# A change to a kernel

A Trainium2 kernel in raw Bass. Each change is traced through the code before it is run; then its result is given, and at the end why.

## The inputs

From the reference program:

~~~python
D_MODEL = 1024
BATCH = 1
SEQ = 256
DEPTH = 2
GRID_W = 64
CTX_LEN = 256
N_MIXERS = 3
N_POOL_LAYERS = len(range(0, DEPTH, N_MIXERS))
N_DIFF_LAYERS = len(range(1, DEPTH, N_MIXERS))
N_NAT_LAYERS = len(range(2, DEPTH, N_MIXERS))
D_FF = ((8 * D_MODEL // 3 + 255) // 256) * 256
N_MOD = 9
POOL_WINDOWS = (2, 4, 8, 16)
POOL_GROUPS = len(POOL_WINDOWS)
POOL_GW = D_MODEL // POOL_GROUPS
DIFF_HEADS = 8
DIFF_HD = D_MODEL // DIFF_HEADS // 2
NAT_HEADS = 16
NAT_HD = D_MODEL // NAT_HEADS
NAT_WIN_ROWS = 8
NAT_WIN_COLS = 16
ROPE_THETA = 10000.0
Q_BLOCK = 128
NORM_EPS = 1e-6
HEAD_DIM = 64
N_A_LAYERS = DEPTH // 2
N_B_LAYERS = DEPTH - N_A_LAYERS
MEM_LEN = 256
MEM_HEADS = 4
MEM_W = MEM_HEADS * HEAD_DIM
RWKV_HEADS = (D_MODEL - MEM_W) // HEAD_DIM
RWKV_W = RWKV_HEADS * HEAD_DIM
DECAY_LORA = 64
AAA_LORA = 64
GATE_LORA = 128
RWKV_SHIFT_W = 3 * RWKV_W + DECAY_LORA + AAA_LORA + GATE_LORA
A_IN_W = RWKV_SHIFT_W + MEM_W
DIL_GROUP_HEADS = 4
BLOCK = 128
def setup_inputs(seed=0):
    out = dict(first_inputs(seed))
    for name, value in second_inputs(seed + 1).items():
        if name != "x":
            out[name + "_2"] = value
    return out
def setup_inputs(seed=0):
    import zlib
    import numpy as np
    out = dict(_drawn_inputs(seed))
    spreads = {}
    factors = {'ffn_pre_norm_2': 4.526,
     'mix_norm_2': 3.098,
     'ffn_post_norm_2': 5.571,
     'mem_norm_2': 8.0,
     'mem_q_norm_2': 8.0,
     'mem_k_norm_2': 8.0,
     'a_w_up_2': 4.593,
     'a_a0_2': 3.288,
     'a_kk_scale_2': 51.008,
     'a_k_a_2': 5.88,
     'a_lnx_g_2': 26.386,
     'a_lnx_b_2': 53.551,
     'b_q_norm_2': 8.0,
     'kv_norm_2': 8.0,
     'kv_k_norm_2': 8.0,
     'rel_bias_2': 12.093}
    for name, (base, spread) in spreads.items():
        noise = np.random.default_rng([zlib.crc32(name.encode()), seed]).standard_normal(out[name].shape)
        drawn = base * np.exp(spread * noise) if base else spread * noise
        out[name] = __import__('jax').numpy.asarray(drawn.astype(out[name].dtype))
    for name, factor in factors.items():
        out[name] = (out[name] * factor).astype(out[name].dtype)
    return out
~~~

## The kernel

This version passes the check below. Parts that the changes do not touch are left out, as marked.

~~~python
import math
from contextlib import ExitStack
import numpy as np
import concourse.bass as bass
from concourse import mybir
D = 1024
KT = D // 128
NX = 256
NTOK = 512
DFF = 2816
GROUPS = DFF // 256
CHUNK = 2048
SLOTS = 3
SHIFT = 8
# ... lines 15 to 20 left out
RW = 768
RT = RW // 128
# ... lines 23 to 40 left out
def constants():
# ... lines 42 to 61 left out
    inv = 10000.0 ** (-np.arange(0, 32, 2, dtype=np.float32) / np.float32(32))
# ... lines 63 to 101 left out
def bias_tables():
# ... lines 103 to 109 left out
    add = np.zeros((32, 3, 512), np.float32)
# ... lines 111 to 142 left out
FIRST = {}
# ... lines 144 to 146 left out
    FIRST[_kind, _i] = len(DONE)
# ... lines 148 to 218 left out
def build(nc, W, ADA, CB, XT, MEMT, VEC, CST, PM, BT, REL, LAM, W0B, LORA, GUP, OUT, stop=None):
    f32, f32r = mybir.dt.float32, mybir.dt.float32r
    ACT, ALU, AX = mybir.ActivationFunctionType, mybir.AluOpType, mybir.AxisListType
    add, sub, mult, amax = ALU.add, ALU.subtract, ALU.mult, ALU.max
# ... lines 223 to 230 left out
    with ExitStack() as ctx:
        def sb(name, shape, dt=f32):
            return ctx.enter_context(nc.sbuf_tensor(name, shape, dt))
        def sem(name):
            return ctx.enter_context(nc.semaphore(name))
# ... lines 236 to 240 left out
        with nc.sbuf_tensor("hh", [128, KT, NTOK], f32r) as hh, nc.sbuf_tensor("hl", [128, KT, NTOK], f32r) as hl:
            pass
        with nc.sbuf_tensor("off_h", [128, SHIFT], f32), nc.sbuf_tensor("hh2", [128, KT, NTOK], f32r) as hh2, nc.sbuf_tensor("hl2", [128, KT, NTOK], f32r) as hl2:
            pass
        big = sb("big", [128, 2 * KT * NTOK + 64])
        with nc.sbuf_tensor("ah", [128, 2, NTOK], f32r) as ah, nc.sbuf_tensor("al", [128, 2, NTOK], f32r) as al:
            pass
        with nc.sbuf_tensor("off_a", [128, SHIFT], f32), nc.sbuf_tensor("ah2", [128, 2, NTOK], f32r) as ah2, nc.sbuf_tensor("al2", [128, 2, NTOK], f32r) as al2:
            pass
        hid = sb("hid", [128, 4 * NTOK + 64])
# ... lines 251 to 263 left out
        ps_g = ctx.enter_context(nc.psum_tensor("ps_g", [128, 2, 512], f32))
        ps_u = ctx.enter_context(nc.psum_tensor("ps_u", [128, 2, 512], f32))
        ps_o = ctx.enter_context(nc.psum_tensor("ps_o", [128, 4, 512], f32))
        bias_rows = nc.dram_tensor("bias_rows", [3 * 4 * 512], f32, kind="Internal")
        def V(name, i=0, n=1):
            return vec[:, vat[name] + i:vat[name] + i + n]
        def C(name, n=128):
            return cst[:, cat[name]:cat[name] + n]
        ident, ones, blk = C("ident"), C("ones"), C("blk")
        BANK = [ps_g[:, 0, :], ps_g[:, 1, :], ps_u[:, 0, :], ps_u[:, 1, :]]
        HALVES = (slice(0, NX), slice(NX, NTOK))
# ... lines 275 to 277 left out
        mm_done = sem("mm_done")
# ... lines 279 to 283 left out
        g_act, u_mul, a_hi, a_ready = sem("g_act"), sem("u_mul"), sem("a_hi"), sem("a_ready")
# ... lines 285 to 290 left out
        y_hi, y_ready = sem("y_hi"), sem("y_ready")
# ... lines 292 to 297 left out
        hn_sq, hn_sum, hn_std, hn_inv, hn_back, hn_done = (sem(n) for n in ("hn_sq", "hn_sum", "hn_std", "hn_inv", "hn_back", "hn_done"))
        at_s, at_m, at_e, at_p = sem("at_s"), sem("at_m"), sem("at_e"), sem("at_p")
        at_b = [sem(f"at_b{i}") for i in range(4)]
        at_t, at_c, at_o, at_y = sem("at_t"), sem("at_c"), sem("at_o"), sem("at_y")
        bi_row, bi_sb, bi_dram = sem("bi_row"), sem("bi_sb"), sem("bi_dram")
# ... lines 303 to 309 stand in the diff
        def cut(tensor, first, count, pattern=None, **kw):
            v = tensor[:, first:first + count]
            return v.rearrange(pattern, **kw) if pattern else v
        pool_m = cut(scr, 0, 8 * NX, "p (g b n) -> p g b n", g=4, b=2)
        pool_z = [cut(hid, 512 * i, 512, "p (b e) -> p b e", b=2) for i in range(4)]
# ... lines 315 to 322 left out
        ROWS = [slice(row, row + 4) for row in ADA_ROWS]
        y_all = cut(tsq, 0, 2048, "p (k n) -> p k n", n=NX)
        probs = [cut(tsq, 2048 + 1024 * i, 1024) for i in range(2)]
        probs_t = [[cut(big, 768 * i, 768, "p (b n) -> p b n", n=128) for i in range(2)]] * 4
        probs_t[0] = [cut(hid, 512 * i, 512, "p (b n) -> p b n", n=128) for i in range(2)]
        rope_t = [cut(hid, 1024 + 512 * i, 512, "p (a n) -> p a n", a=2) for i in range(2)]
# ... lines 329 to 339 left out
        lower, upper = (big[:, SHIFT:SHIFT + 2 * KT * NTOK].rearrange("p (k n) -> p k n", n=NTOK)[:, :, h] for h in HALVES)
        kk, aa, bon = upper[:, 0:RT, :], upper[:, RT:2 * RT, :], lower[:, 0:RT, :]
        z_hid = cut(hid, 256, 1024, "p (a n) -> p a n", n=512)[:, :, 0:256]
        zs = [[upper[:, 12 + j, :] for j in range(3)], [upper[:, 15, :], z_hid[:, 0, :], z_hid[:, 1, :]]]
        kk_sq = x[:, 0:RT, NX:NTOK]
        sin_at = cat["sin"]
        gg = [cst[:, sin_at:sin_at + 256], cst[:, sin_at + 256:sin_at + 512], cut(tsq, 2816, 256), cut(scr, 9900, 256),
# ... lines 347 to 349 left out
        w0b = cut(hid, 1280, RW)
# ... lines 351 to 357 left out
        mp = [cut(scr, 0, 512, "p (m e n) -> p m e n", m=4, e=2),
              cst[:, cat["cos"]:cat["cos"] + 512].rearrange("p (m e n) -> p m e n", m=4, e=2)]
        xs = [cut(scr, 1024 + 1024 * j, 512, "p (m n) -> p m n", m=4) for j in range(2)]
        tx = cut(scr, 1536, 512, "p (m n) -> p m n", m=4)
        ti = cut(big, 7680 + SHIFT, 256, "p (m n) -> p m n", m=4)
        tit = [cut(hid, 0, 256, "p (m n) -> p m n", m=4), cut(scr, 8212, 256, "p (m n) -> p m n", m=4)]
# ... lines 364 to 369 stand in the diff
        ka = cut(hid, 1792, 256, "p (u n) -> p u n", u=2)
        rp = cut(rstd, 0, 256, "p (u n) -> p u n", u=2)
        st2 = cut(rstd, 256, 128, "p (c n) -> p c n", n=64)
        k_g = cut(scr, 3072, 1536, "p (k n) -> p k n", n=NX)
        v_g = cut(scr, 4608, 1536, "p (t n) -> p t n", n=RW)
        q_g = cut(scr, 6144, 1536, "p (k n) -> p k n", n=NX)
        bias = [cut(scr, at, 768, "p (g n) -> p g n", g=3) for at in (8192, 8960, 0, 768)]
        NB = len(bias)
# ... lines 378 to 380 left out
        head_rows, subln_rows = lamb[0:16, 0:NX], [lamb[32:40, 0:NX], hid[32:40, 1024:1024 + NX]]
        SUBLN_BACK = [ps_g[:, 0, :], ps_g[:, 1, :], ps_u[:, 0, :], ps_u[:, 1, :]]
        subln_sums = [ps_o[:, 2, :], ps_u[:, 1, :]]
# ... lines 384 to 391 left out
        MEM_BANKS = [ps_o[:, 3:4, :], ps_u[:, 1:2, :], ps_o[:, 2:3, :]]
        A_BANKS, Z_BANKS, G_BANKS = [BANK[0], BANK[1], ps_o[:, 2, :]], [BANK[2], BANK[3], ps_o[:, 3, :]], [BANK[0], BANK[1], BANK[2]]
        HN_MEM = [ps_o[:, 3, :], BANK[3]]
        third = lambda banks, i: banks[i // 2][:, NX * (i % 2):NX * (i % 2 + 1)]
# ... lines 396 to 428 left out
        def att_mem(l):
            units = []
            for h in range(4):
                k, r = HEADS(h)
                for tt in range(2):
                    t = slice(tt * 128, (tt + 1) * 128)
                    units.append(dict(
                        scores=[((slice(0, 128), 0, slice(0, 256)), mem_q[l][r, k, t], mem_k[r, k, :])], width=256, subs=1, nb=2,
                        rows=r, v=[mem_v[:, b, h * 64:(h + 1) * 64] for b in range(2)],
# ... lines 438 to 478 left out
        ATT = [att_diff(0), att_mem(0), att_mem(1), att_dil()]
        AT0 = [sum(len(a) for a in ATT[:i]) for i in range(5)]
# ... lines 481 to 498 left out
        def _(pool):
# ... lines 500 to 505 left out
            def ada_load(b, slot, i=None, per=0):
                at = (b - ADA_B0) * 128
                rows = ADA[at:at + 128, :] if i is None else ADA[ds(i * (per * 128) + at, 128), :]
                pool.dma_start(ada_w[:, slot, :], rows).then_inc(ad_here[slot], 16)
# ... lines 510 to 551 left out
        def _(act):
            hh, hl, ah, al = wide
            st = {"seq": 0, "k": 0, "t": 0, "h": 0, "hn": 0, "y": 0, "late": []}
            def link(ins):
                st["seq"] += 1
                ins.then_inc(act_seq, 1)
                act.wait_ge(act_seq, st["seq"])
# ... lines 559 to 780 left out
            def dilated_in():
# ... lines 782 to 788 left out
                def root(out):
                    st["hn"] += 1
                    act.wait_ge(hn_sum, st["hn"])
                    nc.scalar.activation(head_rows, BANK[2][0:16, 0:NX], ACT.Sqrt, bias=C("eps", 1)[0:16], scale=1.0 / 64).then_inc(hn_std, 1)
                for t, i in enumerate(B_Q):
                    act.wait_ge(mm_done, DONE[n - 1] + t + 1)
                    nc.scalar.activation(q_g[:, i, :] if i < 6 else mem_q[1][:, i - 6, :], q_bank(t), ACT.Copy).then_inc(o_free, 1)
# ... lines 796 to 806 left out
            def dilated_out():
                exp, copy = attention(3)
                for u in range(8):
# ... lines 810 to 812 left out
                    if u == 3:
                        act.wait_ge(at_y, AT0[3])
                        nc.scalar.activation(hh[:, 2:4, 0:NX], y_all[:, 2:4, :], ACT.Copy).then_inc(y_hi, 1)
                    if u == 6:
                        act.wait_ge(at_y, AT0[3] + 4)
                        nc.scalar.activation(hh[:, 0, 0:NX], y_all[:, 0, :], ACT.Copy).then_inc(y_hi, 1)
                copy(7)
                act.wait_ge(at_y, AT0[4])
                nc.scalar.activation(hh[:, 1, 0:NX], y_all[:, 1, :], ACT.Copy).then_inc(y_hi, 1)
# ... lines 822 to 851 left out
            nc.scalar.activation(sc[:], V("c", 0, 16), ACT.Silu).then_inc(ad_silu, 1)
            act.wait_ge(ad_silu, 1)
            nc.scalar.activation(cs[:, :, 0:2], sc[:].rearrange("p (v k) -> p k v", v=2), ACT.Copy).then_inc(ad_hi, 1)
# ... lines 855 to 862 left out
            def pool_copy(u):
                act.wait_ge(pl_mm, u + 1)
                if u >= 4:
                    act.wait_ge(mm_done, DONE[FIRST["pool", 0] - 1] + 2 * ((u - 4) // 2) + 2)
                nc.scalar.activation(pool_z[u % 4], pool_bank(u), ACT.Copy).then_inc(pl_copied, 1)
# ... lines 868 to 883 left out
            hh, hl, ah, al = narrow
# ... lines 885 to 897 left out
            def decays(i):
# ... lines 899 to 902 left out
                nc.scalar.activation(dinc.rearrange("p (u n) -> p u n", u=2), cum[:, :, 0, :], ACT.Exp, scale=-c0)
                nc.scalar.activation(dexc.rearrange("p (u n) -> p u n", u=2), cum[:, :, 1, :], ACT.Exp, scale=-c0)
                nc.scalar.activation(dinv.rearrange("p (u n) -> p u n", u=2), cum[:, :, 0, :], ACT.Exp, scale=c0).then_inc(rw["dec"], 1)
            def token_major(i):
                act.wait_ge(rw["tp"], i + 1)
                if i == 0:
                    act.wait_ge(at_o, AT0[2])
                if i == 1:
                    act.wait_ge(rw["bon"], 1)
                nc.scalar.activation(tmaj[i % 2][:, 0:2], FREE[1].rearrange("p (e u n) -> p e u n", e=2, u=2), ACT.Copy)
                nc.scalar.activation(tmaj[i % 2][:, 2, :, :], FREE[4][:, 0:256].rearrange("p (u n) -> p u n", u=2), ACT.Copy)
                al_ = FREE[4][:, 256:512].rearrange("p (u q n) -> p q u n", u=2, q=2)
                nc.scalar.activation(xs[i % 2][:, :, 0:64].rearrange("p (q u) n -> p q u n", q=2), al_, ACT.Copy).then_inc(rw["tm"], 1)
            def mv_out(i):
                act.wait_ge(rw["mv"], i + 1)
                nc.scalar.activation(xs[i % 2][:, :, 64:128], FREE[4][:, 0:256].rearrange(quarters, m=4), ACT.Copy).then_inc(rw["mvx"], 1)
            def tx_out(i):
                act.wait_ge(rw["tx"], i + 1)
                nc.scalar.activation(tx, FREE[0].rearrange(quarters, m=4), ACT.Copy).then_inc(rw["txs"], 1)
            recurrent_in()
# ... lines 923 to 929 stand in the diff
                    decays(i + 1)
                if i + 1 < RT:
# ... lines 932 to 944 stand in the diff
            memory_squares(1)
            norm(lambda d: x[:, d, :], NX, None, "split", after(FIRST["kv", 0]), FIRST["kv", 0])
            memory_std(1)
            n = FIRST["kv", 0]
            for c in range(6):
                split_hi(n + c + SLOTS)
                if c in (0, 1):
                    norm(lambda d: x[:, d, :], NX, None, "split", None, FIRST["kv", 0], again=True, o=NX, rows=range(4 * c, 4 * c + 4))
                if c == 3:
                    head_norm()
            nc.scalar.activation(cols[:, 61:62], C("eps", 1), ACT.Silu)
# ... lines 956 to 962 left out
            late_norm(7, lambda d: V("ffn_post_norm_2", KT + d), after(FIRST["ffn", 7]), FIRST["b_out", 0] - 1, NX)
            ffn(7, NX)
        @block.vector
        def _(dve):
            hh, hl, ah, al = wide
            st = {"seq": 0, "k": 0, "t": 0, "hi": 0, "h": 0, "hn": 0, "y": 0, "back": 0, "col": 0, "wide": 0, "late": []}
            stt, tt_, ts_ = nc.vector.scalar_tensor_tensor, nc.vector.tensor_tensor, nc.vector.tensor_scalar
            def link(ins):
                st["seq"] += 1
                ins.then_inc(dve_seq, 1)
                dve.wait_ge(dve_seq, st["seq"])
            def split_lo(n, i=None, per=SLOTS):
# ... lines 975 to 977 left out
                tt_(wlo[:, n % SLOTS, :], wraw[:, n % SLOTS, :], whi[:, n % SLOTS, :].bitcast(f32), sub).then_inc(w_lo, 1)
            def memory_factor(l):
                dve.wait_ge(me_std, l + 1)
                nc.vector.reciprocal(rstd[:, NX:NTOK], rstd[:, NX:NTOK]).then_inc(me_inv, 1)
            def memory_norm(l):
                dve.wait_ge(me_inv, l + 1)
                dve.wait_ge(h_ready, st["h"])
                for d in range(KT + 3):
                    if d < KT:
                        stt(mem_t[d], mem_x[:, d, :], V("mem_norm_2", KT * l + d), rstd[:, NX:NTOK], mult, mult).then_inc(me_t, 1)
                    if d >= 3:
                        dve.wait_ge(me_hi, l * KT + d - 2)
                        tt_(hl[:, d - 3, MEM_HALF[l]], mem_t[d - 3], hh[:, d - 3, MEM_HALF[l]].bitcast(f32), sub).then_inc(me_ready, 1)
            def norm(src, N, A, B, mode, part=None, again=False, early=False, lag=1, o=0, rows=range(KT)):
# ... lines 992 to 998 left out
                def factor(half):
                    dve.wait_ge(nm_std, k + 1)
                    nc.vector.reciprocal(rstd[:, half], rstd[:, half]).then_inc(nm_rstd, 1)
                if by_half:
                    st["wide"] += 1
                    dve.wait_ge(nm_std0, st["wide"])
                    nc.vector.reciprocal(rstd[:, HALVES[0]], rstd[:, HALVES[0]]).then_inc(nm_rstd0, 1)
# ... lines 1006 to 1016 left out
                def scaled(d, j):
# ... lines 1018 to 1021 left out
                    stt(dst, src(d)[:, HALVES[j]], A(d, j), rstd[:, HALVES[j]], mult, mult).then_inc(nm_t, 1)
                    st["t"] += 1
                def rest(d, j):
# ... lines 1025 to 1030 left out
                    if B is None:
                        tt_(hl[:, d, at], t, up, sub).then_inc(h_ready, 1)
                    else:
                        stt(hl[:, d, at], t, B(d, j), up, add, sub).then_inc(h_ready, 1)
# ... lines 1035 to 1043 left out
            def late_low(g, d, o):
# ... lines 1045 to 1047 left out
                stt(hl[:, d, o:o + NX], x[:, d, 0:NX], g(d, 0), hh[:, d, o:o + NX].bitcast(f32), mult, sub).then_inc(h_ready, 1)
            def late_norm(g, first, o):
# ... lines 1050 to 1056 left out
                nc.vector.reciprocal(rstd[:, 0:NX], rstd[:, 0:NX]).then_inc(nm_rstd, 1)
                dve.wait_ge(nm_rstd, k + 1)
            def out_tiles(n):
                for q in range(DONE[n] - (DONE[n - 1])):
                    dve.wait_ge(mm_done, DONE[n - 1] + q + 1)
# ... lines 1062 to 1066 left out
            def ffn(f, N, gate, then=None):
# ... lines 1068 to 1073 left out
                def scale_gate(done, group):
                    dve.wait_ge(mm_done, done)
                    dve.wait_ge(g_act, group)
                    tt_(gate_scaled, ps_g[:, :, 0:NX], factor, mult).then_inc(g_scaled, 1)
                def scale_silu(group):
                    dve.wait_ge(g_act, group + 1)
# ... lines 1080 to 1145 left out
            def ada_out(n, c):
                rows = ada_rows[ROWS[c % 3], 256 * (c // 3):256 * (c // 3 + 1)]
                dve.wait_ge(mm_done, DONE[n])
                nc.vector.tensor_copy(rows, ps_o[0:4, TILE0[n] % BANKS, 0:256]).then_inc(o_free, 1)
            def ada_part(e):
# ... lines 1151 to 1161 left out
                l, first, last = ((0, 0, 1), (0, 1, 3), (1, 0, 1), (1, 1, 3))[e]
# ... lines 1163 to 1205 left out
                dve.wait_ge(o_free, freed(st["tiles"]))
# ... lines 1207 to 1347 left out
            def subln_scale(b):
                dve.wait_ge(sl_back, b + 1)
                y2 = tsq[:, 512 * b:512 * (b + 1)]
                stt(y2, y2, subln_gain, SUBLN_BACK[b], mult, mult).then_inc(sl_y, 1)
            def subln_lo(b):
                st["y"] += 1
                dve.wait_ge(y_hi, st["y"])
                tt_(hl[:, 2 * b:2 * b + 2, 0:NX], y_all[:, 2 * b:2 * b + 2, :], hh[:, 2 * b:2 * b + 2, 0:NX].bitcast(f32), sub).then_inc(y_ready, 1)
# ... lines 1356 to 1369 left out
            tt_(cs[:, :, 2:4], sc[:].rearrange("p (v k) -> p k v", v=2), cs[:, :, 0:2].bitcast(f32), sub).then_inc(ad_lo, 1)
# ... lines 1371 to 1395 left out
            hh, hl, ah, al = narrow
# ... lines 1397 to 1415 left out
            def recurrent_step(t):
                if t == 2:
                    st["tiles"] = TILE0[FIRST["a_in", 0]] + 2
# ... lines 1419 to 1429 left out
                if t == 10:
                    dve.wait_ge(rw["std"], 1)
                    link(ts_(head_rows, head_rows, 1e-12, None, amax))
                    nc.vector.reciprocal(head_rows, head_rows).then_inc(rw["inv"], 1)
                if t == 11:
                    dve.wait_ge(rw["a_act"], RT)
# ... lines 1436 to 1439 left out
                if t == 12:
# ... lines 1441 to 1446 left out
                    tt_(zs[1][2], Z_BANKS[2][:, 256:512], w0b[:, 512:768], add).then_inc(rw["zb"], 1)
                if t == 13:
                    for b in range(3):
                        dve.wait_ge(rw["back"], b + 1)
# ... lines 1451 to 1461 left out
            def features(i):
# ... lines 1463 to 1466 left out
                stt(a[:, :, 0, :], two(kk[:, i, :]), -1.0, two(dexc), mult, mult)
# ... lines 1468 to 1473 left out
            for t, i in enumerate(A_IN):
# ... lines 1475 to 1478 left out
                if t >= 2:
                    dve.wait_ge(o_free, freed(TILE0[n0] + t + 1))
                    stt(proj[:, i, 1:257], moved[:, (t - 2) % 5, 0:256], V("a_shift_mu_2", i), proj[:, i, 1:257], mult, add).then_inc(rw["shift"], 1)
                if 13 <= t < 21:
                    maximum(t - 13)
                if 15 <= t:
                    result(t - 15)
                recurrent_step(t)
                if t % 2 and t < 13:
# ... lines 1488 to 1494 stand in the diff
                dve.wait_ge(rw[which], 2 * i + q + 1)
                tt_(buf[i % 2][:, 2 * q:2 * q + 2], bank[:, 0:256].rearrange("p (m e n) -> p m e n", m=2, e=2), over(masks, 2), mult).then_inc(rw[done], 1)
            def start_transposed(i):
                dve.wait_ge(rw["lpm"], 2 * i + 2)
                link(tt_(tit[i % 2], lp[i % 2][:, :, 0, :], over(C("m1t", CH), 4), mult))
                tt_(tit[i % 2], tit[i % 2], over(C("ident64", CH), 4), add).then_inc(rw["tit"], 1)
            def start_inverse(i):
                dve.wait_ge(rw["tib"], i + 1)
                for q, bank in enumerate((FREE[1], FREE[3])):
                    ins = tt_(ti[:, 2 * q:2 * q + 2, :], bank[:, 0:128].rearrange(by_unit, m=2), over(C("m1", CH), 2), mult)
                link(ins)
                tt_(ti, ti, over(C("ident64", CH), 4), add).then_inc(rw["lmask"], 1)
            def mask_p(i, l):
                dve.wait_ge(rw["p"], 5 * i + l + 1)
                tt_(pp, INV[0].rearrange(by_unit, m=4), over(C(f"m{2 << l}", CH), 4), mult).then_inc(rw["pm"], 1)
            def grow(i, l):
                dve.wait_ge(rw["t"], 5 * i + l + 1)
                if l < 4:
                    tt_(ti, ti, INV[1].rearrange(by_unit, m=4), add).then_inc(rw["ti"], 1)
                t = tit[i % 2]
                tt_(t, t, INV[2].rearrange(by_unit, m=4), add).then_inc(rw["tt"], 1)
            def readout(i):
                dve.wait_ge(rw["rp"], i + 1)
                by_chunk = "p u (c n) -> p u c n"
                tt_(rp.rearrange(by_chunk, c=2), ar[i % 2][:, :, 1, :].rearrange(by_chunk, c=2),
                    ps_o[:, 2:4, 0:128].rearrange("p c (u n) -> p u c n", u=2), add).then_inc(rw["rps"], 1)
            def transitions(i):
                dve.wait_ge(rw["gz"], i + 1)
                nc.vector.tensor_copy(y_all[:, i, :].rearrange("p (u c n) -> p c u n", u=2, c=2),
                                      ps_u[:, :, 384:512].rearrange("p c (u n) -> p c u n", u=2)).then_inc(rw["y_in"], 1)
                for c in (1, 2):
                    tt_(gi[:, c - 1, :], FREE[2 + c % 2][:, 64 * (c // 2):64 * (c // 2) + 64], C("ident64", 64), add)
                for c in range(3):
                    ins = ts_(zd[:, c, :], FREE[2 + c % 2][:, 128 + 64 * (c // 2):192 + 64 * (c // 2)], ends[:, i % 3, c:c + 1], None, mult)
                ins.then_inc(rw["gzs"], 1)
            def state(i, c):
                dve.wait_ge(rw["gzs"], i + 1)
                dve.wait_ge(rw["s"], 2 * i + c + 1)
                stt(st2[:, c, :], FREE[3][:, 256 + 64 * c:320 + 64 * c], ends[:, i % 3, c + 1:c + 2], zd[:, c + 1, :], mult, add).then_inc(rw["ss2"], 1)
            def output(i):
                dve.wait_ge(rw["y_in"], i + 1)
                dve.wait_ge(rw["y"], i + 1)
                y = y_all[:, i, CH:NX]
                tt_(y, y, FREE[2][:, CH:NX], add).then_inc(rw["yout"], 1)
# ... lines 1539 to 1544 stand in the diff
            for q, b in enumerate((4, 0)):
                pairs(0, q, "mp", mp, FREE[b], "mpm")
            start_transposed(0)
            start_inverse(0)
            for i in range(RT + 1):
# ... lines 1550 to 1561 stand in the diff
                    grow(i, 1)
                if post:
                    transitions(i - 1)
                if inv:
                    mask_p(i, 2)
                if i == 0:
# ... lines 1568 to 1573 stand in the diff
                    split_lo(FIRST_AFTER["a_in", 0] - 1 + SLOTS)
                if post:
                    state(i - 1, 1)
                if pre:
# ... lines 1578 to 1583 stand in the diff
                    grow(i, 3)
                if post:
                    output(i - 1)
                if pre:
# ... lines 1588 to 1629 stand in the diff
                    late_low(gain("ffn_post_norm_2", 0), q, NX)
            chunks_out("a_out", 0, take_a, late=1)
            late_norm(gain("ffn_post_norm_2", 0), 2, NX)
            ffn(5, NX, half)
            dve.wait_ge(bi_row, 1)
            for g in range(3):
                tt_(rowb[:, 512 * g:512 * (g + 1)], BANK[1 + g][0:4, :], bt[0:4, 1536 + 512 * g:2048 + 512 * g], add).then_inc(bi_sb, 1)
            norm(xs_, NX, gain("kv_norm_2"), None, "split")
            def take_kv(c, q, tile):
# ... lines 1639 to 1642 left out
                if q == 1:
                    if c in (0, 1):
                        norm(xs_, NX, gain("ffn_pre_norm_2", 1), None, "split", again=True, o=NX, rows=range(4 * c, 4 * c + 4))
                    if c == 2:
                        head_squares((k_g, V("kv_k_norm_2")))
                    elif c == 3:
                        head_factors()
                    elif c == 4:
                        head_scale((k_g, V("kv_k_norm_2")))
            dve.wait_ge(bi_dram, 16)
            st["tiles"] = TILE0[FIRST["kv", 0] + 3]
# ... lines 1654 to 1659 left out
            def dilated_in():
                maximum, normalise, result = attention(2)
                n, B0 = FIRST["b_q", 0], TILE0[FIRST["b_q", 0]]
                squares = hid[:, 0:1536].rearrange("p (k n) -> p k n", n=NX)
# ... lines 1664 to 1675 left out
                tt_(squares[:, 2:4, :], mem_q[1], mem_q[1], mult).then_inc(hn_sq, 1)
# ... lines 1677 to 1686 left out
                tt_(squares[:, 0:5:2, :], q_g[:, 0:5:2, :], q_g[:, 0:5:2, :], mult).then_inc(q_sq, 1)
# ... lines 1688 to 1690 left out
                tt_(squares[:, 1:6:2, :], q_g[:, 1:6:2, :], q_g[:, 1:6:2, :], mult).then_inc(q_sq, 1)
# ... lines 1692 to 1698 left out
            def dilated_out():
# ... lines 1700 to 1702 left out
                def low(k):
                    st["y"] += 1
                    dve.wait_ge(y_hi, st["y"])
                    tt_(hl[:, k, 0:NX], y_all[:, k, :], hh[:, k, 0:NX].bitcast(f32), sub).then_inc(y_ready, 1)
# ... lines 1707 to 1726 left out
                for c in range(2):
                    for j in range(4):
                        dve.wait_ge(mm_done, DONE[n + c - 1] + j + 1)
# ... lines 1730 to 1740 left out
        def _(pe):
            hh, hl, ah, al = wide
            st = {"k": 0, "h": 0, "hn": 0, "y": 0, "sums": 0}
            mm = nc.tensor.matmul
            def chunk(n, i=None, per=SLOTS):
                pe.wait_ge(w_lo, n + 1 if i is None else i * per + (n + 1))
                return n % SLOTS
            def weights(s, cols_):
                return (whi[:, s, :].rearrange("p (k n) -> p k n", n=cols_), wlo[:, s, :].rearrange("p (k n) -> p k n", n=cols_))
            def mm3(out, a, b, first, last):
                mm(out, a[1], b[0], start=first, stop=False)
                mm(out, a[0], b[1], start=False, stop=False)
                return mm(out, a[0], b[0], start=False, stop=last)
            def keep_clock(n, bank):
                for _ in range(n):
                    mm(bank, ones, cst[:, 0:bank.shape[-1]], start=True, stop=True)
# ... lines 1757 to 1786 left out
            def tile(n, q):
                T = TILE0[n] + q
                pe.wait_ge(o_free, T + 1)
                return ps_o[:, T % 4, :]
# ... lines 1791 to 1824 left out
            def ffn(f, N, o=0):
                n0, g0 = FIRST["ffn", f], f * GROUPS
                per, _, tiles, n_up, n_down, n_last = ffn_pass(f)
# ... lines 1828 to 2129 left out
            def y_split():
                st["y"] += 1
                pe.wait_ge(y_ready, st["y"])
# ... lines 2133 to 2179 left out
            hh, hl, ah, al = narrow
# ... lines 2181 to 2199 left out
            def row_sums(out, src, done):
                for i in range(RT):
                    ins = mm(out[0:16, 0:NX], C("sel", 32)[:, 16 - 2 * i:32 - 2 * i], src(i), start=i == 0, stop=i == RT - 1)
                ins.then_inc(done, 1)
            def rows_back(banks, done):
                for i in range(RT):
                    ins = mm(third(banks, i), C("spread", 1024)[0:16, 128 * i:128 * (i + 1)], head_rows, start=True, stop=True)
                    if i % 2:
                        ins.then_inc(done, 1)
# ... lines 2209 to 2289 left out
            def to_tokens(i):
                pe.wait_ge(rw["feat"], i + 1)
                if i:
                    pe.wait_ge(rw["mvx"], i)
# ... lines 2294 to 2310 left out
            def pairs_mp(i, q):
                if q:
                    pe.wait_ge(rw["lpm"], 2 * i + 1)
# ... lines 2314 to 2316 left out
            def pairs_ti(i):
                pe.wait_ge(rw["lpm"], 2 * i + 2)
                if i >= 2:
                    pe.wait_ge(rw["ss2"], 2 * (i - 1))
# ... lines 2321 to 2325 left out
                ins.then_inc(rw["tib"], 1)
            def mix_values(i):
                pe.wait_ge(rw["mpm"], 2 * i + 2)
# ... lines 2329 to 2355 left out
            def solve(i):
                pe.wait_ge(rw["mvx"], i + 1)
                pe.wait_ge(rw["tt"], 5 * (i + 1))
                if i + 1 < RT:
                    pe.wait_ge(rw["mpm"], 2 * (i + 2))
# ... lines 2361 to 2364 left out
            def read_out(i):
                pe.wait_ge(rw["txs"], i + 1)
                if i:
                    pe.wait_ge(rw["yout"], i)
# ... lines 2369 to 2393 left out
                ins.then_inc(rw["gz"], 1)
            states = [None, zd[:, 0, :], st2[:, 0, :], st2[:, 1, :]]
            def carry(i, c):
                if c == 0:
                    pe.wait_ge(rw["gzs"], i + 1)
                else:
                    pe.wait_ge(rw["ss2"], 2 * i + 1)
# ... lines 2401 to 2403 left out
            def output(i):
                pe.wait_ge(rw["rps"], i + 1)
                pe.wait_ge(rw["ss2"], 2 * i + 2)
                for c in range(1, 4):
                    for q in range(2):
# ... lines 2409 to 2414 stand in the diff
            pairs_lp(0, 0)
            pairs_lp(0, 1)
            pairs_mp(0, 0)
            pairs_mp(0, 1)
            pe.wait_ge(at_y, AT0[2])
# ... lines 2420 to 2422 left out
            for i in range(RT + 1):
                inv, post, pre = i < RT, i > 0, i + 1 < RT
                if inv:
                    level_p(i, 0)
                if post:
# ... lines 2428 to 2433 stand in the diff
                    level_p(i, 1)
                if post:
# ... lines 2436 to 2451 stand in the diff
                    pairs_lp(i + 1, 1)
                if inv:
                    level_p(i, 3)
                if post:
                    output(i - 1)
                if pre:
                    pairs_mp(i + 1, 0)
                if inv:
                    level_t(i, 3)
                if pre:
# ... lines 2462 to 2487 stand in the diff
            pe.wait_ge(bt_in, 16)
            pe.wait_ge(rel_in, 16)
            for g in range(3):
                ins = mm(BANK[1 + g][0:4, :], rel[:, 4 * g:4 * g + 4], bt[:, 512 * g:512 * (g + 1)], start=True, stop=True)
# ... lines 2492 to 2508 left out
            project(FIRST["b_out", 0] + 1, NX, rows=4, width=512)
# ... lines 2510 to 2522 left out
~~~

## The check

Each version is built for the chip and then run in the instruction-level simulator with its race detector on. The run must end, and the outputs must be finite and agree with the reference within bounds. A version can fail by a data race, a semaphore race, a deadlock, NaN or inf, wrong values, a read of memory that it has not written, or a refusal by the build. The simulator fills memory that was never written with NaN and refuses most reads of bytes that still belong to an earlier tile.

## Change 1, to the kernel above

~~~diff
--- before.py
+++ after.py
@@ -303,7 +303,7 @@
         rw = {n: sem("rw_" + n) for n in (
             "move", "shift", "lora", "z", "zb", "zs", "a_mm", "a_act", "a_free", "g_mm", "g_act", "sq", "ss", "std", "inv", "back", "kk", "bsq", "bsum", "bout", "bon",
             "cum", "dec", "feat", "tp", "tm", "lp", "lmask", "p", "pm", "t", "ti", "tt", "tit", "mv", "mvx", "tx", "txs", "rp", "rps",
-            "lpm", "mp", "mpm", "tib", "gz", "gzs", "s", "ss2", "y", "y_in", "yout", "mean", "cen", "var", "vstd", "vinv", "vback", "fin")}
+            "lpm", "mp", "mpm", "tib", "gz", "gzs", "s", "ss2", "y", "y_in", "yout", "mean", "centred", "cen", "var", "vstd", "vinv", "vback", "fin")}
         q_sq = sem("q_sq")
         out_done = sem("out_done")
         block = ctx.enter_context(nc.Block())
@@ -364,6 +364,8 @@
         pp = cut(hid, 512, 256, "p (m n) -> p m n", m=4)
         ar = [cut(t, at, 512, "p (u e n) -> p u e n", u=2, e=2) for t, at in ((hid, 1024), (scr, 2560))]
         ends = cols[:, 24:36].rearrange("p (j c) -> p j c", j=3)
+        VAR = [BANK[0], BANK[3]]
+        Y_SQ = [lower[:, 8:10, :], lower[:, 10:12, :], hid[:, 1024:1536].rearrange("p (i n) -> p i n", n=NX)]
         INV = [ps_o[:, 0, 0:256], ps_o[:, 1, 0:256], ps_o[:, 1, 256:512]]
         FREE = [ps_o[:, 3, :], ps_g[:, 0, :], ps_u[:, 0, :], ps_u[:, 1, :], ps_g[:, 1, :]]
         be = cut(hid, 1536, 256, "p (u n) -> p u n", u=2)
@@ -923,7 +925,18 @@
             token_major(0)
             split_hi(FIRST_AFTER["a_in", 0] - 1 + SLOTS)
             mv_out(0)
+            def head_std(part):
+                act.wait_ge(rw["var"], part + 1)
+                nc.scalar.activation(head_rows, VAR[part][0:16, 0:NX], ACT.Sqrt, bias=C("lnx_eps", 1)[0:16], scale=1.0 / 64).then_inc(rw["vstd"], 1)
+            def y_high(b):
+                if b < 3:
+                    act.wait_ge(rw["fin"], b + 1)
+                nc.scalar.activation(hh[:, 2 * b:2 * b + 2, 0:NX], y_all[:, 2 * b:2 * b + 2, :], ACT.Copy).then_inc(y_hi, 1)
             for i in range(RT + 1):
+                if i == RT:
+                    act.wait_ge(at_y, AT0[2])
+                    y_high(3)
+                    head_std(0)
                 if i:
                     tx_out(i - 1)
                 if i + 1 < RT:
@@ -932,13 +945,10 @@
                     token_major(i + 1)
                 if i + 1 < RT:
                     mv_out(i + 1)
-            act.wait_ge(rw["var"], 1)
-            nc.scalar.activation(head_rows, BANK[3][0:16, 0:NX], ACT.Sqrt, bias=C("lnx_eps", 1)[0:16], scale=1.0 / 64).then_inc(rw["vstd"], 1)
-            act.wait_ge(at_y, AT0[2])
-            for b in (3, 0, 1, 2):
-                if b < 3:
-                    act.wait_ge(rw["fin"], b + 1)
-                nc.scalar.activation(hh[:, 2 * b:2 * b + 2, 0:NX], y_all[:, 2 * b:2 * b + 2, :], ACT.Copy).then_inc(y_hi, 1)
+            y_high(0)
+            head_std(1)
+            y_high(1)
+            y_high(2)
             chunks("a_out", 0, late=1)
             late_norm(5, lambda d: V("ffn_post_norm_2", d), after(FIRST["ffn", 5]), FIRST["a_out", 0] - 1, NX)
             ffn(5, NX)
@@ -1488,7 +1498,6 @@
                     split_lo(n0 + t // 2 + SLOTS)
                 if t % 2 and 13 < t < 21:
                     split_lo(n0 + t // 2 - 1 + SLOTS)
-            sq3 = hid[:, 0:1536].rearrange("p (i n) -> p i n", n=NX)
             masks = C("lp_mask").rearrange("p (e n) -> p e n", e=2)
             by_unit = "p (m n) -> p m n"
             def pairs(i, q, which, buf, bank, done):
@@ -1539,6 +1548,33 @@
             def bonus():
                 dve.wait_ge(rw["bout"], 3)
                 tt_(bon, kk_sq, v_, mult).then_inc(rw["bon"], 1)
+            y6 = y_all[:, 0:6, :]
+            def bonus_gate(i):
+                dve.wait_ge(rw["bon"], 1)
+                stt(bon[:, i, :], bon[:, i, :], V("a_lnx_b_2", i), gg[i], add, mult)
+            def centre(i):
+                dve.wait_ge(rw["mean"], i + 1)
+                stt(y6[:, i, :], third(BANK, i), -1.0 / 64, y6[:, i, :], mult, add).then_inc(rw["centred"], 1)
+            def squares(b):
+                dve.wait_ge(rw["centred"], 2 * b + 2)
+                y2 = y6[:, 2 * b:2 * b + 2, :]
+                tt_(Y_SQ[b], y2, y2, mult).then_inc(rw["cen"], 1)
+            def weigh(b):
+                for i in (2 * b, 2 * b + 1):
+                    ins = stt(y6[:, i, :], y6[:, i, :], V("a_lnx_g_2", i), gg[i], mult, mult)
+                link(ins)
+            def head_factor(part):
+                dve.wait_ge(rw["vstd"], part + 1)
+                nc.vector.reciprocal(head_rows, head_rows).then_inc(rw["vinv"], 1)
+            def finish(b):
+                dve.wait_ge(rw["vback"], b + 1)
+                y2 = y6[:, 2 * b:2 * b + 2, :]
+                link(tt_(y2, y2, BANK[b].rearrange("p (i n) -> p i n", n=NX), mult))
+                tt_(y2, y2, bon[:, 2 * b:2 * b + 2, :], add).then_inc(rw["fin"], 1)
+            def y_low(b):
+                st["y"] += 1
+                dve.wait_ge(y_hi, st["y"])
+                tt_(hl[:, 2 * b:2 * b + 2, 0:NX], y_all[:, 2 * b:2 * b + 2, :], hh[:, 2 * b:2 * b + 2, 0:NX].bitcast(f32), sub).then_inc(y_ready, 1)
             result(7)
             for q in range(2):
                 pairs(0, q, "lp", lp, FREE[q], "lpm")
@@ -1550,12 +1586,22 @@
                 inv, post, pre = i < RT, i > 0, i + 1 < RT
                 if inv:
                     mask_p(i, 0)
+                if inv and post:
+                    bonus_gate(i - 1)
+                if i == RT - 1:
+                    bonus_gate(i)
+                if inv:
                     grow(i, 0)
                     mask_p(i, 1)
                 if i == 0:
                     bonus()
+                    dve.wait_ge(rw["g_act"], RT)
                 if post:
                     readout(i - 1)
+                if i == RT - 1:
+                    centre(0)
+                if i == RT:
+                    head_factor(0)
                 if pre:
                     features(i + 1)
                 if inv:
@@ -1568,6 +1614,8 @@
                     split_lo(FIRST_AFTER["a_in", 0] - 2 + SLOTS)
                 if post:
                     state(i - 1, 0)
+                if i == RT - 1:
+                    centre(1)
                 if inv:
                     grow(i, 2)
                 if i == 0:
@@ -1578,6 +1626,10 @@
                     pairs(i + 1, 0, "lp", lp, FREE[0], "lpm")
                 if inv:
                     mask_p(i, 3)
+                if i == RT - 1:
+                    centre(2)
+                    centre(3)
+                    squares(0)
                 if pre:
                     pairs(i + 1, 1, "lp", lp, FREE[1], "lpm")
                 if inv:
@@ -1588,42 +1640,30 @@
                     pairs(i + 1, 0, "mp", mp, FREE[4], "mpm")
                 if inv:
                     mask_p(i, 4)
+                if i == RT - 1:
+                    squares(1)
                 if pre:
                     pairs(i + 1, 1, "mp", mp, FREE[0], "mpm")
                     start_inverse(i + 1)
                 if inv:
                     grow(i, 4)
+                if i == RT - 1:
+                    weigh(0)
+                    weigh(1)
+                    y_low(3)
                 if pre:
                     start_transposed(i + 1)
-            y6 = y_all[:, 0:6, :]
-            for i in range(RT):
-                ins = ts_(bon[:, i, :], bon[:, i, :], V("a_lnx_b_2", i), None, add)
-            dve.wait_ge(rw["mean"], 1)
-            for b in range(3):
-                ins = stt(y6[:, 2 * b:2 * b + 2, :], BANK[b].rearrange("p (i n) -> p i n", n=NX), -1.0 / 64, y6[:, 2 * b:2 * b + 2, :], mult, add)
-            link(ins)
-            tt_(sq3, y6, y6, mult).then_inc(rw["cen"], 1)
-            dve.wait_ge(rw["vstd"], 1)
-            nc.vector.reciprocal(head_rows, head_rows).then_inc(rw["vinv"], 1)
-            for i in range(RT):
-                if i % 2 == 0:
-                    dve.wait_ge(rw["vback"], i // 2 + 1)
-                ins = stt(y6[:, i, :], y6[:, i, :], V("a_lnx_g_2", i), BANK[i // 2][:, NX * (i % 2):NX * (i % 2 + 1)], mult, mult)
-            link(ins)
-            for b in range(3):
-                y2 = y6[:, 2 * b:2 * b + 2, :]
-                ins = tt_(y2, y2, bon[:, 2 * b:2 * b + 2, :], add)
-            link(ins)
-            dve.wait_ge(rw["g_act"], RT)
-            for b in range(3):
-                for i in (2 * b, 2 * b + 1):
-                    ins = tt_(y6[:, i, :], y6[:, i, :], gg[i], mult)
-                ins.then_inc(rw["fin"], 1)
-            dve.wait_ge(rw["fin"], 3)
-            for b in (3, 0, 1, 2):
-                st["y"] += 1
-                dve.wait_ge(y_hi, st["y"])
-                tt_(hl[:, 2 * b:2 * b + 2, 0:NX], y_all[:, 2 * b:2 * b + 2, :], hh[:, 2 * b:2 * b + 2, 0:NX].bitcast(f32), sub).then_inc(y_ready, 1)
+            finish(0)
+            centre(4)
+            centre(5)
+            squares(2)
+            y_low(0)
+            weigh(2)
+            finish(1)
+            head_factor(1)
+            y_low(1)
+            finish(2)
+            y_low(2)
             def take_a(c, q, tile):
                 residual(tile, 2 * c + q, NX, one)
                 if c == 3:
@@ -2409,6 +2449,21 @@
                         u, e = c // 2, c % 2
                         ins = mm(FREE[2][R[q], CH * c:CH * (c + 1)], states[c][R[q]], rp[R[q], u, 64 * e:64 * e + 64], start=True, stop=True)
                 ins.then_inc(rw["y"], 1)
+            def mean(i):
+                pe.wait_ge(rw["yout"], i + 1)
+                mm(third(BANK, i), blk, y_all[:, i, :], start=True, stop=True).then_inc(rw["mean"], 1)
+            def variance(b, first, last):
+                pe.wait_ge(rw["cen"], b + 1)
+                for e in range(2):
+                    i = 2 * b + e
+                    ins = mm(VAR[b // 2][0:16, 0:NX], C("sel", 32)[:, 16 - 2 * i:32 - 2 * i], Y_SQ[b][:, e, :], start=first and e == 0, stop=last and e == 1)
+                if last:
+                    ins.then_inc(rw["var"], 1)
+            def back(b):
+                pe.wait_ge(rw["vinv"], b // 2 + 1)
+                for i in (2 * b, 2 * b + 1):
+                    ins = mm(third(BANK, i), C("spread", 1024)[0:16, 128 * i:128 * (i + 1)], head_rows, start=True, stop=True)
+                ins.then_inc(rw["vback"], 1)
             to_tokens(0)
             values(7)
             pe.wait_ge(at_y, AT0[2] - 1)
@@ -2428,6 +2483,8 @@
                     solve(i - 1)
                 if inv:
                     level_t(i, 0)
+                if i == RT - 1:
+                    mean(0)
                 if pre:
                     decay_sums(i + 1)
                 if inv:
@@ -2436,16 +2493,23 @@
                     read_out(i - 1)
                 if inv:
                     level_t(i, 1)
+                if i == RT - 1:
+                    mean(1)
                 if pre:
                     to_tokens(i + 1)
                 if inv:
                     level_p(i, 2)
                 if post:
                     carry(i - 1, 0)
+                if i == RT - 1:
+                    pe.wait_ge(rw["mvx"], RT)
+                    mean(2)
                 if pre:
                     pairs_lp(i + 1, 0)
                 if inv:
                     level_t(i, 2)
+                if i == RT - 1:
+                    mean(3)
                 if post:
                     carry(i - 1, 1)
                 if pre:
@@ -2462,26 +2526,43 @@
                     pairs_mp(i + 1, 1)
                 if inv:
                     level_p(i, 4)
+                if i == RT - 1:
+                    variance(0, True, False)
                 if pre:
                     pairs_ti(i + 1)
                 if inv:
                     level_t(i, 4)
+                if i == RT - 1:
+                    variance(1, False, True)
                 if pre:
                     mix_values(i + 1)
-            pe.wait_ge(rw["yout"], RT)
-            for b in range(3):
-                ins = mm(BANK[b], blk, y_all[:, 2 * b:2 * b + 2, :], start=True, stop=True)
-            ins.then_inc(rw["mean"], 1)
-            keep_clock(4, BANK[3])
-            pe.wait_ge(rw["cen"], 1)
-            row_sums(BANK[3], lambda i: hid[:, NX * i:NX * (i + 1)], rw["var"])
-            keep_clock(3, ps_o[:, 0, :])
-            pe.wait_ge(rw["vinv"], 1)
-            rows_back(BANK, rw["vback"])
-            keep_clock(7, ps_o[:, 0, :])
-            for b in range(4):
-                y_split()
-            for c in range(4):
+            n = FIRST["a_out", 0]
+            w = [weights(chunk(n + b), 256) for b in range(2)]
+            out = [tile(n + t // 2, t % 2)[:, 0:NX] for t in range(4)]
+            def a_out(tiles, rows):
+                for t in tiles:
+                    c = slice(128 * (t % 2), 128 * (t % 2 + 1))
+                    for k in rows:
+                        ins = mm3(out[t], (w[t // 2][0][:, k, c], w[t // 2][1][:, k, c]), (hh[:, k, 0:NX], hl[:, k, 0:NX]), k == 6, k == 5)
+                    if rows[-1] == 5:
+                        ins.then_inc(mm_done, 1)
+            back(0)
+            mean(4)
+            mean(5)
+            back(1)
+            y_split()
+            a_out((0, 1), (6, 7))
+            variance(2, True, True)
+            a_out((2, 3), (6, 7))
+            y_split()
+            a_out((0, 1), (0, 1))
+            back(2)
+            a_out((2, 3), (0, 1))
+            y_split()
+            a_out((0, 1, 2, 3), (2, 3))
+            y_split()
+            a_out((0, 1, 2, 3), (4, 5))
+            for c in range(2, 4):
                 project(FIRST["a_out", 0] + c, NX)
             late_norm()
             ffn(5, NX, o=NX)
~~~

### Trace

1. The hunks, in order.
- `rw` gains `"centred"`.
- `VAR = [BANK[0], BANK[3]]` is new, and so is `Y_SQ`: `lower[8:10]`, `lower[10:12]`, `hid[:, 1024:1536]`.
- ACT: `head_std(part)` and `y_high(b)` are new. At `i == RT`, block 3 and `head_std(0)` are issued. The tail is reordered.
- DVE: `sq3` goes. `bonus_gate`, `centre`, `squares`, `weigh`, `head_factor`, `finish` and `y_low` replace the tail and are spread over i = 5 and 6.
- PE: `mean(i)`, `variance` and `back` are new. `mean(0..3)` and `variance(0/1)` run inside i = 5. After the loop come `back(0)`, `mean(4)`, `mean(5)`, `back(1)`, then `a_out` in pieces with `variance(2)` and `back(2)` between them. The old `pe.wait_ge(rw["yout"], RT)` and the `keep_clock` calls go.

2. Banks. `BANK` = ps_g0, ps_g1, ps_u0, ps_u1. `FREE` = ps_o3, ps_g0, ps_u0, ps_u1, ps_g1. So BANK[0]=FREE[1], BANK[1]=FREE[4], BANK[2]=FREE[2] and BANK[3]=FREE[3]. `third(BANK, i)` places means 0,1 in ps_g0, means 2,3 in ps_g1 and means 4,5 in ps_u0, 256 columns each.

3. Column overlap of squares. `lower[k]` starts at float 8+512k of `big`. The narrow `hh[:, k, 0:NX]` is `lower[k]`, and `hl[:, k, 0:NX]` is `lower[8+k]`. Can `y_low(0)` overwrite `Y_SQ[0]` = lower[8:10] before `variance(0)` reads it? `y_low(0)` waits for the second `y_hi` of this phase, which follows `fin` 1, then `vback` 1, `vinv` 1, `vstd` 1, `var` 1, and that increment comes after both variances of part 0. Closed. `y_low(1)` on lower[10:12] closes the same way. `y_high(0)` writes lower[0:2], where `bon` 0,1 live, after `act.wait_ge(rw["fin"], 1)`, and `finish(0)` was their last reader. Closed.

4. Semaphore counts.
- `centred`: `squares(b)` waits 2, 4, 6, and the `centre` calls before it give at least 2, 4, 6.
- `cen`: 1, 2, 3. `var`: `variance(1, False, True)` gives 1 and `variance(2, True, True)` gives 2, matching `head_std` parts 0 and 1.
- `vinv`: `back(0)` and `back(1)` wait 1, `back(2)` waits 2.
- `y_hi` order is 3, 0, 1, 2 on ACT, and `y_low` runs 3, 0, 1, 2 on DVE. PE consumes rows (6,7), (0,1), (2,3), (4,5). They match.

5. Deadlock walk. ACT at i = 6 waits `var` 1. PE reaches `variance(1)` in i = 5 needing `cen` 2, which DVE gives after `mask_p(5, 4)`, and `level_p(5, 4)` stands before both variances. DVE's `y_low(3)` needs `y_hi`, which ACT gives after attention and before `head_std(0)`. `head_factor(0)` follows `readout(5)`, which needs `read_out(5)`; PE has not stopped by then, since `back(0)` is after the loop. For part 1: `squares(2)` precedes `variance(2)`, ACT gives `y_high(0)` before `head_std(1)`, and PE's first `y_split` needs only `y_low(3)`. No cycle appears.

6. Means 0 to 3, data. `mean(0)` waits `yout` 1 and writes ps_g0. Its earlier reader was `start_inverse(5)`, whose `lmask` increment comes from the last op of that step, and whose result `ti` is the input of level 0; the wait inside `level_p` is left out. Mean 2 overwrites ps_g1, last read by `mv_out(5)`: `pe.wait_ge(rw["mvx"], RT)` closes that.

7. Means 0 and 1, bank. Can `mean(1)` write ps_g0 columns 256:512 while `centre(0)` reads columns 0:256? DVE at i = 5 runs grow(0), mask_p(1), readout(4), centre(0). PE runs read_out(4), level_t(5,1), mean(1). `mean(1)` waits only `yout` 2, long met. `centred` is waited on by DVE alone, and the printed `pm` for level 1 comes before `centre(0)`. The printed lines do not order the two. The Trainium skill's PSUM page says TensorE writing and VectorE reading one bank and quadrant together collide even at disjoint columns. By contrast, `centre(2)` follows `mask_p(5, 3)`, whose `level_p(5, 3)` is issued after `mean(3)`, so that bank is ordered. Whether the detector works per bank here is less sure, so an overlap of bytes is sought next.

8. Mean 4. It writes `BANK[2][:, 0:256]` = ps_u0 columns 0:256, with `pe.wait_ge(rw["yout"], 5)`. Who else uses ps_u0 at the end? PE `output(5)` writes `FREE[2][R[q], CH * c:CH * (c + 1)]` for c = 1..3, and DVE `output(5)` does `tt_(y, y, FREE[2][:, CH:NX], add).then_inc(rw["yout"], 1)`, reading up to column 255 of the same bank. That read is what raises `yout` from 5 to 6.

9. Is `mean(4)` held until that read by something else? PE's sequence after `output(5)`, with inv and pre false at i = 6, is: `chunk(n)`, `chunk(n+1)`, four `tile` waits, `back(0)`, `mean(4)`.
- `w_lo`: the printed low splits of this phase stand at early trips, not after DVE `output(5)`.
- `o_free`: no printed op at or after DVE `output(5)`, before `finish(0)`, increments it, nor does ACT's loop.
- `back(0)`: waits `vinv` 1. `head_factor(0)` is issued at i = 6 directly after `readout(5)`, ahead of `transitions(5)`, `state(5, 0)`, `state(5, 1)` and `output(5)`.
- PE `output(5)` waited `ss2` 12, given by `state(5, 1)`, still before DVE `output(5)`.
- `yout` 5 comes from DVE `output(4)` in trip 5, and `read_out(5)` has already waited for it.

10. Consequence. Once PE `output(5)` finishes, it raises `y` to 6. DVE then starts its read of ps_u0 columns 64:256, while PE proceeds through `back(0)` (two matmuls into ps_g0) to `mean(4)`, overwriting ps_u0 columns 0:256. Nothing orders the read before the write. The old tail had `pe.wait_ge(rw["yout"], RT)` ahead of any BANK write, which covered this; only `mean(5)` now waits for 6, one matmul too late.

11. The same tail has a second bank overlap: `centre(4)` may read ps_u0 columns 0:256 as `mean(5)` writes 256:512. `variance(2)` into ps_u1 follows `cen` 3, which DVE raises after `state(5, 1)`, its last reader of that bank. Closed. `back(1)` into ps_g1 follows `vinv` 1, after `centre(3)`. Closed.

12. Weighing. Counts, aliases of `big` and progress hold. `mean(4)` against the DVE read in `output(5)` is an unordered access to the same PSUM bytes, independent of any bank rule. The ps_g0 overlap of `mean(1)` and `centre(0)` is another, at bank level and met earlier in the run. Both are data races. Wrong values would be only their possible consequence. The forecast is that the race detector reports one of them.

Verdict before the run: it fails with a data race (chance of passing: 5 in 100).

### Result

The version failed with a data race.

~~~text
PsumBankConflict: PSUM bank conflict (core 0): PE WRITE(ps_g) and the earlier DVE READ(ps_g) both use PSUM bank 0, partitions 0-31, and nothing orders them: the earlier instruction is DVE instruction #2064 and engine PE is only synchronized with DVE instructions through #2062.
Prior Instruction I-4431 : DVE TensorScalarPtr wait:S[rw_mean]>=1 out=[dt.float32@tsq_set:[[4096, 128], [1, 256]]] in=[dt.float32@ps_g_set:[[1024, 128], [1, 256]], -0.015625, dt.float32@tsq_set:[[4096, 128], [1, 256]]] op0=AluOpType.mult reverse0=False op1=AluOpType.add reverse1=False apply_transpose=False is_tensor_scalar_addr=False is_scalar_tensor_tensor=True is_tensor_tensor_scan=False negate_second_output=False  update:S[rw_centred]++1
Current Instruction I-11478 :  PE Matmult wait:S[rw_yout]>=2 out=[dt.float32@ps_g_set+256:[[1024, 128], [1, 256]]] in=[dt.float32@tsq_set+256:[[4096, 128], [1, 256]], dt.float32@cst_set+256:[[3543, 128], [1, 128]]] start_tensor_calc=True stop_tensor_calc=True tile_size=(128, 128) tile_position=(0, 0)  update:S[rw_mean]++1
~~~

## Trying a fix

Step 7: DVE #2064 (`rw_mean`>=1) is `centre(0)`; the PE Matmult (`rw_yout`>=2, `ps_g_set+256`) is `mean(1)`, synchronized only through #2062. Each bank's centres must wait for both means; steps 8 to 11 require `mean(4)` to wait for `yout` 6.

~~~diff
--- before.py
+++ after.py
@@ -1554,5 +1554,5 @@
                 stt(bon[:, i, :], bon[:, i, :], V("a_lnx_b_2", i), gg[i], add, mult)
             def centre(i):
-                dve.wait_ge(rw["mean"], i + 1)
+                dve.wait_ge(rw["mean"], 2 * (i // 2) + 2)
                 stt(y6[:, i, :], third(BANK, i), -1.0 / 64, y6[:, i, :], mult, add).then_inc(rw["centred"], 1)
             def squares(b):
@@ -2451,5 +2451,5 @@
                 ins.then_inc(rw["y"], 1)
             def mean(i):
-                pe.wait_ge(rw["yout"], i + 1)
+                pe.wait_ge(rw["yout"], 2 * (i // 2) + 2)
                 mm(third(BANK, i), blk, y_all[:, i, :], start=True, stop=True).then_inc(rw["mean"], 1)
             def variance(b, first, last):
~~~

Both means of a bank now precede its first `centre`, and `mean(4)` follows the last `output` read. No cycle appears: `mean(1)` needs only `mask_p(5, 1)` and earlier DVE work, judging by the printed order, and DVE reaches `output(5)` before waiting on `finish(0)`. Counts stay unchanged. Left-out lines, mainly `level_t` and the buffers under `Y_SQ`, could still hide a second fault. Chance of passing: 82 in 100.

The patched version failed with a data race.

~~~text
RaceCondition: Single-core race (core 0)
WRITE(tsq) without proper synchronization with prior op READ(tsq) which is DVE instruction #2109, but this WRITE is only synchronized with DVE instructions through #2108.
Prior Instruction I-4512 : DVE TensorTensor wait:S[rw_centred]>=6 out=[dt.float32@hid_set+1024:[[2112, 128], [1, 512]]] in=[dt.float32@tsq_set+1024:[[4096, 128], [1, 512]], dt.float32@tsq_set+1024:[[4096, 128], [1, 512]]] op=AluOpType.mult  update:S[rw_cen]++1
[cut]
~~~

### A second try, on top of the first

The run shows that the first fault is gone and another one that it hid now shows. The prior READ, DVE #2109 with `rw_centred`>=6, is `squares(2)` on `y6[:, 4:6, :]`, `tsq_set+1024`. The message is cut before the WRITE; it is likely `weigh(2)`, which overwrites those columns in place. Between them stands only `y_low(0)`, whose `y_hi`, the second of this phase, follows `fin` 1, raised before `squares(2)`. The wait for `centred` 6 covers `centre(5)`, which fits #2108, and queue order alone does not order the write. The old tail had the wait for `vstd` between. For blocks 0 and 1, `grow(5, 4)` and the link in `weigh(0)` likely give the order. The repair must wait for `cen` b + 1; placed in `weigh`, it covers all three blocks.

~~~diff
--- before.py
+++ after.py
@@ -1561,4 +1561,5 @@
                 tt_(Y_SQ[b], y2, y2, mult).then_inc(rw["cen"], 1)
             def weigh(b):
+                dve.wait_ge(rw["cen"], b + 1)
                 for i in (2 * b, 2 * b + 1):
                     ins = stt(y6[:, i, :], y6[:, i, :], V("a_lnx_g_2", i), gg[i], mult, mult)
~~~

`squares(b)` raises `cen` to b + 1 on completion, so `weigh(b)` cannot write before its reads end. Each `squares` call precedes its `weigh` in the same queue, so no cycle arises, and no count changes. The waits for 1 and 2 come when `cen` may already be 2; those increments come in order from one engine. A further hidden fault in the reordered `a_out` tail remains the main risk. Chance of passing: 80 in 100.

The patched version passed the check.

The pass bears out the three waits together. The first two were never run apart; the wait in `weigh` is the only line that differs between the second failing run and the pass. That the cut WRITE was `weigh(2)` is inferred from the printed order, and the pass agrees with it. The patched version was not run on a chip. It cures the races and gives up the overlap of `centre(0)` with `mean(1)`. "must wait for both means" is too strong: `mean(1)` could wait for `centred` 1. That `grow(5, 4)` orders block 0 rests on `level_t`, left out.

## Why change 1 failed

The deciding rule for the first fault is per bank and 32 partitions: the Trainium skill's PSUM page says that disjoint columns still collide. The old tail wrote all means first, incremented `mean` once on the last, and DVE waited for that. On a chip the run can go wrong when the two accesses overlap: the page reports `PSUM_COLLISION` and wrong read data.

For the second fault, the race check asks for a completion between a read and a later write of the same bytes, even within DVE's queue. The old tail's squares were covered through `cen`, `var` and `vstd` before the scaling.

The trace in hindsight. Step 7 decided it, and the result settles its doubt whether "the detector works per bank": it does. One false statement stands in step 1, without effect on the verdict: the new DVE steps are not all in i = 5 and 6. `bonus_gate` runs from i = 1 to 5, only `head_factor(0)` stands in i = 6, and `finish`, `centre(4)`, `centre(5)`, `squares(2)`, `weigh(2)`, `head_factor(1)` and `y_low(0..2)` come after the loop.

Step 12 put the `mean(4)` write first; the failing run stopped earlier, so that race was not seen in a run but stands in the printed lines. The patched version closes it, and step 11's overlap of `centre(4)` with `mean(5)` too. Step 12's "Counts, aliases of `big` and progress hold" left out the accesses to `y6`: no step compared the reads of `squares(2)` with the in-place writes of `weigh(2)`. Step 6 leaned partly on a wait inside left-out lines, and step 9 could check `w_lo` and `o_free` only in the printed ones.

To carry over. When one whole-bank PSUM result is split into per-part matmuls, each with its own reader on another engine, check that the parts which share a bank and a group of 32 partitions are ordered against each other's readers, even at disjoint columns. When a reordered tail drops a wait, check every later write that it ordered, in-place writes on the same engine too.
